# A change to a kernel

A Trainium2 kernel in raw Bass. Each change is traced through the code before it is run; then its result is given, and at the end why.

## The inputs

From the reference program:

~~~python
D_MODEL = 1024
BATCH = 1
SEQ = 512
DEPTH = 2
CTX_LEN = 256
GRID_W = 64
MIX_WIDTH = D_MODEL
GLA_HEADS = 4
GLA_DV = MIX_WIDTH // 2 // GLA_HEADS
GLA_DK = GLA_DV // 2
GLA_RANK = 16
GLA_TAU = 16.0
GLA_CHUNK = 64
GLA_K_W = GLA_HEADS * GLA_DK
GLA_V_W = GLA_HEADS * GLA_DV
FOURIER_GROUPS = 4
FOURIER_WIDTH = MIX_WIDTH // 4
CONV_GROUPS = 4
CONV_WIDTH = MIX_WIDTH - GLA_V_W - FOURIER_WIDTH
CONV_K = 3
FFN_HIDDEN = -(-8 * D_MODEL // (3 * 256)) * 256
RMS_EPS = 1e-6
N_MOD = 6
STATE_COLS = GLA_K_W + GLA_V_W + 2 * GLA_RANK
IN_COLS = STATE_COLS + GLA_K_W + GLA_V_W + FOURIER_WIDTH + 3 * CONV_WIDTH
STATE_SPLITS = [GLA_K_W, GLA_K_W + GLA_V_W, GLA_K_W + GLA_V_W + GLA_RANK]
kernel_name = "hybrid_gla_fourier_conv_dit_block"
_drawn_inputs = setup_inputs
def setup_inputs(seed: int = 0) -> dict:
    key = jax.random.key(seed)
    ks = jax.random.split(key, 24)
    f32 = jnp.float32
    D = D_MODEL
    def nrm(k, shape, scale):
        return jax.random.normal(k, shape, f32) * scale
    def gain(k, shape):
        return 1.0 + 0.05 * jax.random.normal(k, shape, f32)
    return {
        "x": nrm(ks[0], (BATCH, SEQ, D), 1.0),
        "c": nrm(ks[1], (BATCH, D), 1.0),
        "ctx": nrm(ks[2], (BATCH, CTX_LEN, D), 1.0),
        "c_ctx": nrm(ks[3], (D,), 1.0),
        "w_mod": nrm(ks[4], (DEPTH, D, N_MOD * D), 0.5 * D ** -0.5),
        "b_mod": nrm(ks[5], (DEPTH, N_MOD * D), 0.02),
        "g_mix_pre": gain(ks[6], (DEPTH, D)),
        "g_mix_post": gain(ks[7], (DEPTH, D)),
        "g_ffn_pre": gain(ks[8], (DEPTH, D)),
        "g_ffn_post": gain(ks[9], (DEPTH, D)),
        "w_in": nrm(ks[10], (DEPTH, D, IN_COLS), D ** -0.5),
        "w_dec_f": nrm(ks[11], (DEPTH, GLA_RANK, GLA_K_W), GLA_RANK ** -0.5),
        "b_dec_f": nrm(ks[12], (DEPTH, GLA_K_W), 0.1),
        "w_dec_b": nrm(ks[13], (DEPTH, GLA_RANK, GLA_K_W), GLA_RANK ** -0.5),
        "b_dec_b": nrm(ks[14], (DEPTH, GLA_K_W), 0.1),
        "gla_norm_w": gain(ks[15], (DEPTH, GLA_V_W)),
        "conv_w": nrm(ks[16], (DEPTH, CONV_K, CONV_WIDTH), CONV_K ** -0.5),
        "conv_b": nrm(ks[17], (DEPTH, CONV_WIDTH), 0.02),
        "w_out": nrm(ks[18], (DEPTH, MIX_WIDTH, D), MIX_WIDTH ** -0.5),
        "w_ffn_in": nrm(ks[19], (DEPTH, D, 2 * FFN_HIDDEN), D ** -0.5),
        "w_ffn_out": nrm(ks[20], (DEPTH, FFN_HIDDEN, D), FFN_HIDDEN ** -0.5),
    }
def setup_inputs(seed=0):
    import zlib
    import numpy as np
    out = dict(_drawn_inputs(seed))
    spreads = {}
    factors = {'ctx': 2.79,
     'c_ctx': 4.06,
     'g_mix_post': 3.214,
     'g_ffn_post': 3.18,
     'b_dec_f': 4.914,
     'b_dec_b': 4.862,
     'gla_norm_w': 5.357,
     'conv_b': 8.0}
    for name, (base, spread) in spreads.items():
        noise = np.random.default_rng([zlib.crc32(name.encode()), seed]).standard_normal(out[name].shape)
        drawn = base * np.exp(spread * noise) if base else spread * noise
        out[name] = __import__('jax').numpy.asarray(drawn.astype(out[name].dtype))
    for name, factor in factors.items():
        out[name] = (out[name] * factor).astype(out[name].dtype)
    return out
~~~

## The kernel

This version passes the check below. Parts that the changes do not touch are left out, as marked.

~~~python
from contextlib import ExitStack
import numpy as np
import concourse.bass as bass
from concourse import mybir
from concourse.alu_op_type import AluOpType as ALU
F32 = mybir.dt.float32
F32R = mybir.dt.float32r
I32 = mybir.dt.int32
ACT = mybir.ActivationFunctionType
P = 128
DEPTH, D, SEQ, CTX = 2, 1024, 512, 256
TOK = SEQ + CTX
KT = D // P
TT_ALL, TT_LAT = TOK // P, SEQ // P
HEADS, DK, DV, RANK, CHUNK = 4, 64, 128, 16, 64
HID = 2816 // P
BLOCKS = (8, 8, 6)
EPS = 1e-6
LN_SET = "natural_log_exp_and_others"
KW, VW, FW = HEADS * DK, HEADS * DV, 256
C_LR = KW + VW
C_Q = C_LR + 2 * RANK
C_R = C_Q + KW
C_F = C_R + VW
C_B, C_C, C_U = C_F + FW, C_F + 2 * FW, C_F + 3 * FW
W_IN = ([("lr", 0, C_LR)] + [("k", j, j * P) for j in range(2)] + [("v", j, KW + j * P) for j in range(4)]
        + [("r", j, C_R + j * P) for j in range(4)] + [("q", j, C_Q + j * P) for j in range(2)]
        + [("f", j, C_F + j * P) for j in range(2)] + [("c", j, C_C + j * P) for j in range(2)]
        + [("u", j, C_U + j * P) for j in range(2)] + [("b", j, C_B + j * P) for j in range(2)])
STATE_NAMES = ("lr", "k", "v")
STEPS = [(0, 4), (1, 5), (0, 5), (1, 4), (0, 0), (1, 3), (0, 1), (1, 2), (0, 2), (1, 1), (0, 3), (1, 0)]
FILLS = ((5, 5, 5, 5, 5, 5), (5, 5, 4, 4))
PB, PG, PCW, PCB, PGN, PCOLS = 0, 48, 80, 86, 88, 92
def tiles_of(L):
    return (4, 5, 0, 1, 2, 3) if L == 0 else (0, 1, 2, 3)
def fill_of(L, tt):
    sizes = FILLS[0] + FILLS[1]
    at = len(FILLS[0]) * L + tiles_of(L).index(tt)
    return sum(sizes[:at]), sizes[at]
def build_order():
    order = [("start", 0, 0, 8), ("sums", 0, 0), ("start", 0, 8, 8), ("prenorm", 0, 0)]
    mod = [16]
    def mod_one(L):
        if L == 0 and mod[0] < 48:
            order.append(("mod", 0, mod[0]))
            mod[0] += 1
    for L in range(DEPTH):
        z, t, s, d = list(range(TT_ALL)), list(range(6)), list(range(12)), list(range(12))
        for x, (name, j, _) in enumerate(W_IN):
            order.append(("proj", L, x))
            mod_one(L)
            if 1 <= x <= 3:
                order.append(("z", L, z.pop(0)))
                order.append(("z", L, z.pop(0)))
            if 4 <= x <= 8:
                order.append(("turn", L, t.pop(0)))
            if x == 4:
                mod_one(L)
                order.append(("turn", L, t.pop(0)))
            if x >= 10:
                if s:
# ... lines 62 to 64 left out
        while d:
            if s:
                order.append(("suffix", L, s.pop(0)))
            mod_one(L)
            order.append(("dstate", L, d.pop(0)))
        tiles = tiles_of(L)
        for tt in tiles:
            order.append(("four", L, tt))
            mod_one(L)
        for g in (0, 1):
            order.append(("gate", L, tiles[0], g))
        for s4 in range(5 if L == 0 else 4):
            order.append(("dft", L, s4))
            mod_one(L)
        if L == 0:
            order.append(("modend", 0))
        for a, tt in enumerate(tiles):
# ... lines 82 to 103 left out
ORDER = build_order()
def chunks_of(e):
    kind, L = e[0], e[1]
    if kind == "start":
        return [("mod", L, m) for m in range(e[2], e[2] + e[3])]
    if kind == "fill":
        m, n = fill_of(L, e[2])
        return [("mod", 1, i) for i in range(m, m + n)]
    if kind == "mod":
        return [("mod", L, e[2])]
    if kind == "proj":
        return [("in", L, W_IN[e[2]][2])]
    if kind == "dft":
        return [("dft", e[2])]
    if kind == "wout":
        return [("out", L, m) for m in range(KT)]
    if kind == "ffn_in":
        out = []
        for p in range(e[3], e[3] + BLOCKS[e[2]]):
            out += [("fin", L, p), ("fin", L, HID + p)]
        return out
    if kind == "ffn_out":
        first = sum(BLOCKS[:e[2]])
        return [("fout", L, m, first, BLOCKS[e[2]]) for m in range(KT)]
    return []
def tokens(L, name=None):
    return TOK if L == 0 or name in STATE_NAMES else SEQ
def segments(T):
    return [(0, SEQ, 0)] + ([(SEQ, TOK, 1)] if T > SEQ else [])
def norm_tokens(e):
    return TOK if e[1] == 0 or (e[0] != "postnorm" and e[2] == 0) else SEQ
class Plan:
    def __init__(self):
        self.n0, self.full, self.before, self.evac, self.acc = {}, {}, {}, {}, {}
        n, used, kinds, copies, acc = 0, dict.fromkeys(("A0", "A1", "N0", "N1", "G0", "G1"), 0), {}, {}, 0
        g = 0
        for e in ORDER:
            kind, L = e[0], e[1]
            self.n0[e] = n
            n += len(chunks_of(e))
            units = []
            if kind == "start" and e[2] == 0:
                units = ["G0"]
            elif kind == "proj":
                units = [f"A{acc % 2}"]
                self.acc[e] = acc % 2
# ... lines 150 to 186 left out
            for u in units:
                used[u] += 1
            fk = kind
            if kind in ("start", "mod", "modend", "fill", "coef", "proj", "dft", "sums", "prenorm", "wout", "ffn_in",
                        "ffn_out"):
                fk = None
            if fk:
# ... lines 194 to 197 left out
    def tile_turn(L, tt):
        return tiles_of(L).index(tt) % 2
PLAN = Plan()
N_MOD0 = 16
LOW_V = (0, 3, 5, 7)
RAW, RING = 2, 4
N_CHUNKS = PLAN.total
def bass_hybrid_block(nc: bass.Bass, stream, xT, pos_row, pos_col, cols, wdec, masks, mats, wide, x_keep, out):
    with ExitStack() as ctx:
        def sb(name, shape, dt=F32, stack=None):
            return (stack or ctx).enter_context(nc.sbuf_tensor(name, shape, dt))
        def sem(name):
            return ctx.enter_context(nc.semaphore(name))
# ... lines 211 to 222 left out
        ident = sb("ident", [P, P])
        eps = sb("eps", [P, 1])
        csil = sb("csil", [P, KT, 2])
        c4 = sb("c4", [P, KT, 4], F32R)
        modT = sb("modT", [P, 48, 2])
        coef = sb("coef", [P, DEPTH, 6, KT, 2])
        dec = sb("dec", [P, 12, 4])
        start, mix, ffn = ExitStack(), ExitStack(), ExitStack()
        with start:
            raw0 = sb("raw0", [P, N_MOD0, 1024], stack=start)
        with ffn:
            y = sb("y", [P, KT, TOK], stack=ffn)
            hidden, norm = ExitStack(), ExitStack()
            with hidden:
# ... lines 237 to 246 left out
        with mix:
# ... lines 248 to 252 left out
            S = sb("S", [P, 2, 12, 2, DV], stack=mix)
            r_s = sb("r_s", [P, 4, TOK], stack=mix)
            early, late = ExitStack(), ExitStack()
            with early:
                lrT = sb("lrT", [33, TOK], stack=early)
                eu = sb("eu", [P, 2, KW], stack=early)
                vst = sb("vst", [P, 2, TOK], stack=early)
                zs = sb("zs", [P, 2, 2 * KW], stack=early)
                cgz = sb("cgz", [P, 2, TOK], stack=early)
# ... lines 262 to 264 left out
            with late:
                E = sb("E", [P, 2, 2, 3, 2, P], stack=late)
                Pm = sb("Pm", [P, 2, 2, 2, 2, P], stack=late)
                osq = sb("osq", [P, 4 * P], stack=late)
                rb = sb("rb", [P, 2, 4, P], stack=late)
        def ps(name, n):
            return ctx.enter_context(nc.psum_tensor(name, [P, n], F32))
        A = [ps("A0", 1024), ps("A1", 1024)]
        N = ps("N", 1024)
        G = [ps("G0", 512), ps("G1", 512)]
        first_in = [sem(f"first_in{j}") for j in range(N_MOD0)]
        raw_in = [sem(f"raw_in{j}") for j in range(RAW)]
        hi_done, lo_done, chunk_used = sem("hi_done"), sem("lo_done"), sem("chunk_used")
        free = {u: sem(f"free_{u}") for u in ("A0", "A1", "N0", "N1", "G0", "G1")}
# ... lines 279 to 281 left out
        x_kept, x_back, out_sent = sem("x_kept"), sem("x_back"), sem("out_sent")
# ... lines 283 to 292 left out
            sem("ssq_ready"), sem("rstd_ready"), sem("xnew_ready"), sem("sq_ready"), sem("sq_used"))
        haff_ready, hhi_ready = sem("haff_ready"), sem("hhi_ready")
        hlo_ready_p, hlo_ready_v, yn_ready = sem("hlo_ready_p"), sem("hlo_ready_v"), sem("yn_ready")
        mod_read, coef_step = sem("mod_read"), sem("coef_step")
        ghi_ready, g_ready = sem("ghi_ready"), sem("g_ready")
        dve_step, act_step = sem("dve_step"), sem("act_step")
        def col(L, at, n=1):
            return par[:, L * PCOLS + at:L * PCOLS + at + n]
        def turn(L, tt):
            return tiles_of(L).index(tt) % 2
        def nth(L, tt):
            return 6 * L + tiles_of(L).index(tt)
        def lo_wait(eng, n):
            eng.wait_ge(lo_done, n - N_MOD0 + 1)
        def read_out(eng, e):
            for u, before in PLAN.before[e]:
                eng.wait_ge(free[u], before + 1)
        def proj(L, name, j):
            return ("proj", L, [w[:2] for w in W_IN].index((name, j)))
        def pre_no(L, which):
            return 2 * L + which
        def h_wait(eng, q, k):
            behind = sum(v < k for v in LOW_V)
            if k in LOW_V:
                eng.wait_ge(hlo_ready_v, len(LOW_V) * q + behind + 1)
            else:
                eng.wait_ge(hlo_ready_p, (KT - len(LOW_V)) * q + k - behind + 1)
        def unit_of(e):
            u = PLAN.before[e][0][0]
            return G[int(u[1])][:, :]
        def o_at(b, h):
            pr, hp = divmod(h, 2)
            return A[b][:, hp * 512 + pr * P:hp * 512 + (pr + 1) * P]
        def o_all(b, mean):
            return A[b][:, :].rearrange("p (q m r) -> p q m r", q=2, m=2)[:, :, mean, :]
        def y_all(h, tt):
            return h[:, 0:4, tt * P:(tt + 1) * P].rearrange("p (r q) t -> p q r t", q=2)
# ... lines 330 to 348 left out
            def low(n, i=None):
                at = n - N_MOD0 + 1
                pool.wait_ge(hi_done, at if i is None else 4 * i + at)
                pool.tensor_tensor(w_lo[:, n % RING, :], raw[:, n % RAW, :], w_hi[:, n % RING, :].bitcast(F32),
                                   ALU.subtract).then_inc(lo_done, 1)
            def low_until(end):
                n, rounds = done[0], (end - done[0]) // 4
                if rounds > 1:
                    with pool.Fori(0, rounds, 1) as i:
                        for j in range(4):
                            low(n + j, i)
                    n += 4 * rounds
                for m in range(n, end):
                    low(m)
                done[0] = end
# ... lines 364 to 380 left out
        def _(pe):
            def unit_free(e):
                for u, before in PLAN.before[e]:
                    if before:
                        pe.wait_ge(free[u], before)
            def split_matmul(dst, n, T, k, src, first, last):
                s, (hi, lo) = n % RING, src
                wh, wl = w_hi[:, s, k * P:(k + 1) * P], w_lo[:, s, k * P:(k + 1) * P]
                for a, b, p in ((wh, hi, 0), (wh, lo, 1), (wl, hi, 2)):
                    for t0, t1, _ in segments(T):
                        m = pe.matmul(dst[:, t0:t1], a, b[:, k, t0:t1], start=(first and p == 0), stop=(last and p == 2))
                return m
            def project(dst, n, T, src, K=KT, ready=None):
                for k in range(K):
                    if ready:
                        ready(k)
                    m = split_matmul(dst, n, T, k, src, k == 0, k == K - 1)
                m.then_inc(chunk_used, 1)
            def mod_matmul(dst, n):
                for k in range(KT):
                    for w in (w_hi, w_lo):
                        m = pe.matmul(dst, w[:, n % RING, k * P:(k + 1) * P], c4[:, k, :],
                                      start=(k == 0 and w is w_hi), stop=(k == KT - 1 and w is w_lo))
                m.then_inc(chunk_used, 1)
            H = (h_hi, h_lo)
            for e in ORDER:
                kind, L = e[0], e[1]
                n0 = PLAN.n0[e]
                if kind == "start":
                    pe.wait_ge(csil_ready, 1)
                    for m in range(e[2], e[2] + e[3]):
                        pe.wait_ge(first_in[m], 16)
                        for k in range(KT):
                            mm = pe.matmul(G[0][:, 2 * m:2 * m + 2], raw0[:, m, k * P:(k + 1) * P], csil[:, k, :],
                                           start=(k == 0), stop=(k == KT - 1))
                        mm.then_inc(chunk_used, 1)
                elif kind == "mod":
                    if e[2] == 16:
                        pe.wait_ge(c_ready, 1)
                    unit_free(e)
                    lo_wait(pe, n0)
                    mod_matmul(N[:, 4 * e[2]:4 * e[2] + 4], n0)
                elif kind == "fill":
                    b = turn(L, e[2])
                    unit_free(("o", L, e[2]))
                    for j in range(len(chunks_of(e))):
                        lo_wait(pe, n0 + j)
                        mod_matmul(A[b][:, 4 * j:4 * j + 4], n0 + j)
                elif kind == "proj":
                    name, j, _ = W_IN[e[2]]
                    unit_free(e)
                    lo_wait(pe, n0)
                    ready = (lambda k: h_wait(pe, pre_no(L, 0), k)) if e[2] == 0 else None
                    project(A[PLAN.acc[e]], n0, tokens(L, name), H, ready=ready)
                elif kind == "z":
# ... lines 436 to 440 left out
                    pe.matmul(unit_of(e), lrT[0:33, tt * P:(tt + 1) * P], wd[:, :],
                              start=True, stop=True).then_inc(full["z"], 1)
                elif kind == "turn":
                    unit_free(e)
# ... lines 445 to 447 left out
                    for tt in range(TT_ALL):
                        m = pe.transpose(G[tt // 4][:, (tt % 4) * P:(tt % 4 + 1) * P], src[:, tt * P:(tt + 1) * P], ident[:, :])
                    m.then_inc(full["turn"], 1)
                elif kind == "suffix":
                    g, tt = STEPS[e[2]]
# ... lines 453 to 483 left out
                elif kind == "dft":
# ... lines 485 to 494 left out
                    for ch in range(2):
                        dst = A[ch][:, SEQ:TOK] if ctx_part else A[ch][:, 0:SEQ]
                        for a, tt in enumerate(tts):
                            for part in range(2):
# ... lines 499 to 502 left out
                                for p, (l, r) in enumerate(((lhs[0], w_hi), (lhs[0], w_lo), (lhs[1], w_hi))):
                                    m = pe.matmul(dst, l, r[:, s, o:o + w], start=(first and p == 0), stop=(last and p == 2))
                    m.then_inc(chunk_used, 1)
                elif kind == "gate":
                    tt, g = e[2], e[3]
# ... lines 508 to 513 left out
                elif kind == "score":
                    tt = e[2]
                    b = turn(L, tt)
                    unit_free(e)
                    pe.wait_ge(qk_ready, 2 * (nth(L, tt) + 1))
                    for g in range(2):
                        for pr in range(2):
                            for hp in range(2):
                                row = slice(hp * 64, hp * 64 + 64)
                                o = hp * 512 + (g * 2 + pr) * P
                                m = pe.matmul(N[:, o:o + P], E[row, b, g, 1, pr, :], E[row, b, g, 0, pr, :], start=True, stop=True)
                    m.then_inc(full["score"], 1)
                elif kind == "o":
                    tt = e[2]
                    b = turn(L, tt)
                    unit_free(e)
                    pe.wait_ge(mod_read, nth(L, tt) + 1)
                    read_out(pe, ("score", L, tt))
                    read_out(pe, ("dstate", L, 11))
                    for h in range(HEADS):
# ... lines 534 to 543 left out
                elif kind == "msq":
                    b = turn(L, e[2])
                    pe.wait_ge(osq_ready, nth(L, e[2]) + 1)
                    for hp in range(2):
                        m = pe.matmul(A[b][:, hp * 512 + 256:hp * 512 + 512], one_v[:, :], osq[:, hp * 256:(hp + 1) * 256],
                                      start=True, stop=True)
                    m.then_inc(full["msq"], 1)
                elif kind == "wout":
                    T = tokens(L)
                    pe.wait_ge(ylo_ready, 6 * L + len(tiles_of(L)))
                    read_out(pe, ("dft", L, 0))
                    pe.wait_ge(conv_ready, 2 * (L + 1))
                    with pe.Fori(0, KT // 4, 1) as i:
                        for j in range(4):
                            pe.wait_ge(lo_done, 4 * i + (n0 + j - N_MOD0 + 1))
                            pe.wait_ge(free[f"A{j % 2}"], 2 * i + (PLAN.acc[e][j % 2] + j // 2))
                            project(A[j % 2], n0 + j, T, H)
                elif kind == "ffn_in":
                    T, nb = tokens(L), BLOCKS[e[2]]
                    tile = (lambda k: h_wait(pe, pre_no(L, 1), k)) if e[2] == 0 else None
                    with pe.Fori(0, nb // 2, 1) as i:
                        for j in range(4):
                            pe.wait_ge(lo_done, 4 * i + (n0 + j - N_MOD0 + 1))
                            pe.wait_ge(free[f"A{j % 2}"], 2 * i + (PLAN.acc[e][j % 2] + j // 2))
                            project(A[j % 2], n0 + j, T, H, ready=tile if j == 0 else None)
                elif kind == "ffn_out":
                    T = tokens(L)
                    last = 1 + HID * L + sum(BLOCKS[:e[2] + 1])
                    pe.wait_ge(g_ready, last - 1)
                    def ready(k):
                        if k == BLOCKS[e[2]] - 1:
                            pe.wait_ge(g_ready, last)
# ... lines 576 to 596 left out
        def _(act):
            steps = [0]
            def link(ins):
                steps[0] += 1
                ins.then_inc(act_step, 1)
                act.wait_ge(act_step, steps[0])
            def high(n, i=None, per=4):
                if n >= N_CHUNKS:
                    return
                r = 16 * ((n - N_MOD0) // RAW + 1)
                act.wait_ge(raw_in[n % RAW], r if i is None else (16 * per // RAW) * i + r)
                src = raw[:, n % RAW, :]
                if n >= N_MOD0 + RING:
                    act.wait_ge(chunk_used, n - RING + 1 if i is None else per * i + (n - RING + 1))
                act.activation(w_hi[:, n % RING, :], src, ACT.Copy).then_inc(hi_done, 1)
            def normalise(e, T, dst, parts, eps_col):
                for (a, b, u) in parts:
                    act.activation(dst[:, a:b], N[:, a:b], ACT.Ln, bias=eps_col).then_inc(free[u], 1)
                read_out(act, e)
                return act.activation(dst[:, 0:T], dst[:, 0:T], ACT.Exp, scale=-0.5)
# ... lines 617 to 621 left out
            for dst, src in ((mask, masks), (mat, mats), (chan, wide[:, 0:256]), (one_d, wide[:, 256:384]),
                             (one_v, wide[:, 384:512]), (ident, wide[:, 512:640])):
                act.dma_start(dst[:], src).then_inc(consts_in, 16)
            act.dma_start(wd[:, :], wdec[:, 0, :]).then_inc(wd_in, 16)
            act.wait_ge(par_in, 16)
            act.activation(csil[:, :, :], par[:, DEPTH * PCOLS:DEPTH * PCOLS + 16].rearrange("p (v k) -> p k v", v=2),
                           ACT.Silu).then_inc(csil_ready, 1)
            act.wait_ge(csil_ready, 1)
            act.activation(c4[:, :, 0:2], csil[:, :, :], ACT.Copy).then_inc(c4hi_ready, 1)
            act.preload_act_table_set(LN_SET)
            act.wait_ge(eps_set, 1)
            for e in ORDER:
                kind, L = e[0], e[1]
                n0, nc_ = PLAN.n0[e], len(chunks_of(e))
                if kind in ("mod", "fill"):
                    for j in range(nc_):
                        high(n0 + j + RING)
                elif kind == "proj":
                    name, j, _ = W_IN[e[2]]
                    T = tokens(L, name)
                    high(n0 + RING)
# ... lines 643 to 648 left out
                    src = A[PLAN.acc[e]]
                    act.wait_ge(chunk_used, n0 + 1)
                    if name == "v" and j >= 2:
                        act.wait_ge(full["turn"], 6 * L + j + 1)
                    dst = {"lr": lrT[0:32, 0:T], "k": kT[:, j % 2, 0:T], "v": vst[:, j % 2, 0:T], "q": qT[:, j % 2, 0:T],
                           "f": uF[:, j % 2, 0:T], "c": cgz[:, j % 2, 0:T], "b": bg[:, j % 2, 0:T], "r": r_s[:, j, 0:T]}[name]
# ... lines 655 to 668 left out
                elif kind == "turn":
                    j = e[2]
                    act.wait_ge(full["turn"], PLAN.full[e])
                    dst = ktok[:, :, j * P:(j + 1) * P] if j < 2 else vtok[:, :, (j - 2) * P:(j - 1) * P]
                    for half, (a, b) in enumerate(((0, 4), (4, 6))):
# ... lines 674 to 686 left out
                elif kind == "dft":
                    high(n0 + RING)
                    if e[2] == 0:
                        for j in range(2):
                            act.wait_ge(conv_f, 2 * L + j + 1)
                            act.activation(h_hi[:, 6 + j, 0:tokens(L)], bg[:, j, 0:tokens(L)], ACT.Copy).then_inc(conv_hi, 1)
                    if e[2] == (3 if L else 4):
                        act.wait_ge(chunk_used, n0 + 1)
                        for ch in range(2):
                            act.activation(h_hi[:, 4 + ch, 0:tokens(L)], A[ch][:, 0:tokens(L)], ACT.Copy).then_inc(four_hi, 1)
                elif kind == "gate":
                    tt, g = e[2], e[3]
# ... lines 699 to 701 left out
                    if nth(L, tt) - 6 * L >= 2:
                        act.wait_ge(full["o"], 6 * L + tiles_of(L).index(tt) - 1)
                    elif tiles_of(L).index(tt) == 0:
                        read_out(act, ("dstate", L, 11))
# ... lines 706 to 710 left out
                elif kind == "o":
                    b = turn(L, e[2])
                    act.wait_ge(full["o"], PLAN.full[e])
                    if tiles_of(L).index(e[2]) >= 1:
                        act.wait_ge(full["msq"], nth(L, e[2]))
                    act.activation(osq[:, :].rearrange("p (q r) -> p q r", q=2), o_all(b, 0), ACT.Square).then_inc(osq_ready, 1)
                elif kind == "msq":
# ... lines 718 to 725 left out
                    act.wait_ge(yg_ready, q + 1)
                    act.activation(y_all(h_hi, e[2]), rb[:, b, :, :].rearrange("p (q r) t -> p q r t", q=2), ACT.Copy).then_inc(yhi_ready, 1)
                elif kind == "wout":
                    act.wait_ge(ylo_ready, 6 * L + len(tiles_of(L)))
                    for k in range(0, KT, 4):
                        act.dma_start(x[:, k:k + 4, :], x_keep[:, k:k + 4, :]).then_inc(x_back, 16)
                    with act.Fori(0, KT // 4, 1) as i:
                        for j in range(4):
                            high(n0 + j + RING, i)
                elif kind == "ffn_in":
# ... lines 736 to 739 left out
                    with act.Fori(0, nb // 2, 1) as i:
                        for q in range(2):
                            c = n0 + 2 * q
                            high(c + RING, i)
                            act.wait_ge(chunk_used, 4 * i + (c + 1))
                            act.wait_ge(g_ready, 2 * i + (p0 + q + 1))
                            act.activation(sil[:, 0:T], A[0][:, 0:T], ACT.Silu).then_inc(free["A0"], 1)
                            high(c + 1 + RING, i)
                            act.wait_ge(free["A1"], 2 * i + (PLAN.acc[e][1] + q + 1))
                            act.activation(g_hi[:, bass.ds(2 * i + q, 1), 0:T], sqb[:, 0:1, 0:T], ACT.Copy).then_inc(ghi_ready, 1)
                elif kind == "ffn_out":
                    if n0 + KT + RING > N_CHUNKS:
# ... lines 752 to 757 left out
                elif kind == "postnorm":
                    T = norm_tokens(e)
# ... lines 760 to 768 left out
                elif kind == "sums":
                    T = norm_tokens(e)
# ... lines 771 to 785 left out
                elif kind == "prenorm":
                    q = pre_no(L, e[2])
                    for k in range(KT):
                        act.wait_ge(haff_ready, KT * q + k + 1)
                        T = norm_tokens(e)
# ... lines 791 to 799 left out
        def _(dve):
            steps = [0]
            def link(ins):
                steps[0] += 1
                ins.then_inc(dve_step, 1)
                dve.wait_ge(dve_step, steps[0])
            dve.memset(eps[:, :], EPS).then_inc(eps_set, 1)
            dve.memset(coef[:, 0, 0, 0, :], 0.0).then_inc(g_ready, 1)
            dve.wait_ge(c4hi_ready, 1)
            dve.tensor_tensor(c4[:, :, 2:4], csil[:, :, :], c4[:, :, 0:2].bitcast(F32), ALU.subtract).then_inc(c_ready, 1)
            def gather(L, a, b, src):
                for v in range(2):
                    m = dve.tensor_tensor(modT[:, a:b, v], src[:, :, v], col(L, PB + a, b - a), ALU.add)
                if src.shape[2] == 4:
                    link(m)
                    m = dve.tensor_tensor(modT[:, a:b, :], modT[:, a:b, :], src[:, :, 2:4], ALU.add)
                return m
            def coefficients(L, a, b):
                for w in range(a // KT, b // KT):
                    src = modT[:, w * KT:(w + 1) * KT, :]
                    for v in range(2):
                        if w % 3 == 0:
                            m = dve.tensor_copy(coef[:, L, w, :, v], src[:, :, v])
                        else:
                            gain = col(L, PG + KT * {1: 0, 2: 1, 4: 2, 5: 3}[w], KT)
                            m = dve.scalar_tensor_tensor(coef[:, L, w, :, v], src[:, :, v], 1.0 if w % 3 == 1 else 0.0,
                                                         gain, ALU.add, ALU.mult)
                m.then_inc(coef_step, 1)
            for e in ORDER:
                kind, L = e[0], e[1]
                n0 = PLAN.n0[e]
                if kind == "start" and e[2] == 0:
                    dve.wait_ge(x_in, 64)
                    for k in range(KT):
                        p = posr[:, k, :].rearrange("p (r c) -> p r c", c=1).to_broadcast([P, 8, 64]) if k < 4 else \
                            posc[:, k - 4:k - 3, :].to_broadcast([P, 8, 64])
                        xk = x[:, k, 0:SEQ].rearrange("p (r c) -> p r c", r=8)
                        dve.tensor_tensor(xk, xk, p, ALU.add).then_inc(xnew_ready, 1)
                elif kind == "start":
                    dve.wait_ge(chunk_used, N_MOD0)
                    gather(0, 0, 16, G[0][:, 0:32].rearrange("p (m v) -> p m v", v=2)).then_inc(free["G0"], 1)
                    dve.wait_ge(free["G0"], 1)
                    coefficients(0, 0, 16)
                    dve.wait_ge(coef_step, 1)
                elif kind == "modend":
                    at = [x for x in ORDER if x[0] == "mod"][-1]
                    dve.wait_ge(chunk_used, PLAN.n0[at] + 1)
                    gather(0, 16, 48, N[:, 64:192].rearrange("p (m v) -> p m v", v=4)).then_inc(free["N0"], 1)
                    dve.wait_ge(free["N0"], PLAN.before[("mod", 0, 16)][0][1] + 1)
                    coefficients(0, 16, 48)
                    dve.wait_ge(coef_step, 2)
                elif kind == "fill":
                    m, n = fill_of(L, e[2])
                    dve.wait_ge(chunk_used, n0 + n)
                    src = A[turn(L, e[2])][:, 0:4 * n].rearrange("p (m v) -> p m v", v=4)
                    gather(1, m, m + n, src).then_inc(mod_read, 1)
                elif kind == "coef":
                    dve.wait_ge(mod_read, 6 * L + len(tiles_of(L)))
                    coefficients(1, *((24, 48) if L else (0, 24)))
                    dve.wait_ge(coef_step, 3 + L)
                elif kind == "proj":
                    name, j, _ = W_IN[e[2]]
                    T = tokens(L, name)
# ... lines 863 to 867 left out
                    if name == "u":
                        read_out(dve, proj(L, "c", j))
                        dve.wait_ge(chunk_used, n0 + 1)
                        m = dve.tensor_tensor(cgz[:, j, 0:T], cgz[:, j, 0:T], A[PLAN.acc[e]][:, 0:T], ALU.mult)
                        m.then_inc(free[f"A{PLAN.acc[e]}"], 1)
# ... lines 873 to 883 left out
                elif kind == "z":
# ... lines 885 to 890 left out
                    m = dve.scalar_tensor_tensor(ls[:, tt, :], unit_of(e), 0.0, zs[:, b, :], ALU.min, ALU.subtract)
                    m.then_inc(free[PLAN.before[e][0][0]], 1)
                elif kind == "suffix":
                    g, tt = STEPS[e[2]]
# ... lines 895 to 924 left out
                elif kind == "dft":
                    T = tokens(L)
# ... lines 927 to 974 left out
                elif kind in ("wout", "ffn_out"):
                    T = tokens(L)
# ... lines 977 to 1007 left out
                            dve.tensor_tensor(sil[:, 0:T], sil[:, 0:T], A[1][:, 0:T], ALU.mult).then_inc(free["A1"], 1)
# ... lines 1009 to 1012 left out
                elif kind == "postnorm":
                    T = norm_tokens(e)
# ... lines 1015 to 1027 left out
                elif kind == "prenorm":
                    T = norm_tokens(e)
                    q = pre_no(L, e[2])
                    dve.wait_ge(rstd_ready, 2 * q + 1)
                    def low(k):
                        dve.wait_ge(hhi_ready, KT * q + k + 1)
                        for t0, t1, v in segments(T):
                            m = dve.scalar_tensor_tensor(h_lo[:, k, t0:t1], y[:, k, t0:t1], coef[:, L, 3 * e[2], k, v:v + 1],
                                                         h_hi[:, k, t0:t1].bitcast(F32), ALU.add, ALU.subtract)
                        m.then_inc(hlo_ready_v, 1)
# ... lines 1038 to 1045 left out
def stream_layout(a):
    out = np.zeros((N_CHUNKS, P, 1024), np.float32)
    ang = lambda n: 2 * np.pi * (np.outer(np.arange(n), np.arange(n)) % n) / n
    dft = {}
    for n in (SEQ, CTX):
        s = 1.0 / np.sqrt(n * 64.0)
        dft[n] = (np.cos(ang(n)) * s, -np.sin(ang(n)) * s)
    def tile(w, k0, K, m):
        return w[k0 * P:(k0 + K) * P, m:m + P].reshape(K, P, -1).transpose(1, 0, 2)
    for e in ORDER:
# ... lines 1056 to 1071 left out
def constants():
# ... lines 1073 to 1076 left out
    before, after = same & (s_ <= t_), same & (s_ >= t_)
# ... lines 1078 to 1085 left out
        chan[r, g * 64:g * 64 + 64] = np.cos(a)
        chan[r, P + g * 64:P + g * 64 + 64] = np.sin(a)
    wide = np.concatenate([chan, np.full((P, P), 1.0 / D), np.full((P, P), 1.0 / DV), np.eye(P),
                           ], 1)
    rows = SEQ // 64
    row, c = np.repeat(np.arange(rows, dtype=np.float32), 64), np.tile(np.arange(64, dtype=np.float32), rows)
    quarter = D // 4
# ... lines 1093 to 1096 left out
def feature_major(a):
    return np.ascontiguousarray(a.T.reshape(-1, P, a.shape[0]).transpose(1, 0, 2))
def kernel(**inputs):
# ... lines 1100 to 1104 left out
    masks, mats, wide, pos = constants()
    column = lambda v: v.reshape(-1, P).T
    cols = []
    for L in range(DEPTH):
# ... lines 1109 to 1112 left out
    for L in range(DEPTH):
# ... lines 1114 to 1128 left out
    args = [nc.dram_tensor(k, v.shape, _mybir.dt.from_np(v.dtype), kind="ExternalInput").ap() for k, v in arrays.items()]
    args.append(nc.dram_tensor("x_keep", (P, KT, TOK), F32, kind="Internal").ap())
    args.append(nc.dram_tensor("out_0_dram", (P, KT, SEQ), F32, kind="ExternalOutput").ap())
# ... lines 1132 to 1136 left out
~~~

## The check

Each version is built for the chip and then run in the instruction-level simulator with its race detector on. The run must end, and the outputs must be finite and agree with the reference within bounds. A version can fail by a data race, a semaphore race, a deadlock, NaN or inf, wrong values, a read of memory that it has not written, or a refusal by the build. The simulator fills memory that was never written with NaN and refuses most reads of bytes that still belong to an earlier tile.

## Change 1, to the kernel above

~~~diff
--- before.py
+++ after.py
@@ -29,7 +29,8 @@
         + [("u", j, C_U + j * P) for j in range(2)] + [("b", j, C_B + j * P) for j in range(2)])
 STATE_NAMES = ("lr", "k", "v")
 STEPS = [(0, 4), (1, 5), (0, 5), (1, 4), (0, 0), (1, 3), (0, 1), (1, 2), (0, 2), (1, 1), (0, 3), (1, 0)]
-FILLS = ((5, 5, 5, 5, 5, 5), (5, 5, 4, 4))
+MC = 66
+FILLS = ((5, 5, 5, 5, 5, 5), (5, 5, 5, 3))
 PB, PG, PCW, PCB, PGN, PCOLS = 0, 48, 80, 86, 88, 92
 def tiles_of(L):
     return (4, 5, 0, 1, 2, 3) if L == 0 else (0, 1, 2, 3)
@@ -37,25 +38,31 @@
     sizes = FILLS[0] + FILLS[1]
     at = len(FILLS[0]) * L + tiles_of(L).index(tt)
     return sum(sizes[:at]), sizes[at]
+def before_fill(L, tt):
+    return (FILLS[0] + FILLS[1])[len(FILLS[0]) * L + tiles_of(L).index(tt) - 1]
 def build_order():
     order = [("start", 0, 0, 8), ("sums", 0, 0), ("start", 0, 8, 8), ("prenorm", 0, 0)]
     mod = [16]
-    def mod_one(L):
-        if L == 0 and mod[0] < 48:
-            order.append(("mod", 0, mod[0]))
-            mod[0] += 1
+    def mods(L, n):
+        if L == 0:
+            if mod[0] > 16:
+                order.append(("mturn", 0) + before[0])
+            if mod[0] < 48:
+                before[0] = (mod[0], n)
+                order.append(("mod", 0, mod[0], n))
+                mod[0] += n
+    before = [None]
     for L in range(DEPTH):
         z, t, s, d = list(range(TT_ALL)), list(range(6)), list(range(12)), list(range(12))
         for x, (name, j, _) in enumerate(W_IN):
             order.append(("proj", L, x))
-            mod_one(L)
+            mods(L, 2 if x < 11 else 1)
             if 1 <= x <= 3:
                 order.append(("z", L, z.pop(0)))
                 order.append(("z", L, z.pop(0)))
             if 4 <= x <= 8:
                 order.append(("turn", L, t.pop(0)))
             if x == 4:
-                mod_one(L)
                 order.append(("turn", L, t.pop(0)))
             if x >= 10:
                 if s:
@@ -65,17 +72,15 @@
         while d:
             if s:
                 order.append(("suffix", L, s.pop(0)))
-            mod_one(L)
             order.append(("dstate", L, d.pop(0)))
         tiles = tiles_of(L)
         for tt in tiles:
             order.append(("four", L, tt))
-            mod_one(L)
+        mods(L, 0)
         for g in (0, 1):
             order.append(("gate", L, tiles[0], g))
         for s4 in range(5 if L == 0 else 4):
             order.append(("dft", L, s4))
-            mod_one(L)
         if L == 0:
             order.append(("modend", 0))
         for a, tt in enumerate(tiles):
@@ -110,7 +115,7 @@
         m, n = fill_of(L, e[2])
         return [("mod", 1, i) for i in range(m, m + n)]
     if kind == "mod":
-        return [("mod", L, e[2])]
+        return [("mod", L, e[2] + j) for j in range(e[3])]
     if kind == "proj":
         return [("in", L, W_IN[e[2]][2])]
     if kind == "dft":
@@ -143,7 +148,7 @@
             n += len(chunks_of(e))
             units = []
             if kind == "start" and e[2] == 0:
-                units = ["G0"]
+                units = ["G0", "A0", "A1"]
             elif kind == "proj":
                 units = [f"A{acc % 2}"]
                 self.acc[e] = acc % 2
@@ -187,7 +192,7 @@
             for u in units:
                 used[u] += 1
             fk = kind
-            if kind in ("start", "mod", "modend", "fill", "coef", "proj", "dft", "sums", "prenorm", "wout", "ffn_in",
+            if kind in ("start", "mod", "mturn", "modend", "fill", "coef", "proj", "dft", "sums", "prenorm", "wout", "ffn_in",
                         "ffn_out"):
                 fk = None
             if fk:
@@ -223,13 +228,15 @@
         ident = sb("ident", [P, P])
         eps = sb("eps", [P, 1])
         csil = sb("csil", [P, KT, 2])
-        c4 = sb("c4", [P, KT, 4], F32R)
+        c4 = sb("c4", [P, KT, MC], F32R)
+        sel = sb("sel", [4, 2])
         modT = sb("modT", [P, 48, 2])
         coef = sb("coef", [P, DEPTH, 6, KT, 2])
         dec = sb("dec", [P, 12, 4])
         start, mix, ffn = ExitStack(), ExitStack(), ExitStack()
         with start:
             raw0 = sb("raw0", [P, N_MOD0, 1024], stack=start)
+            mrow0 = sb("mrow0", [2, N_MOD0 * P], stack=start)
         with ffn:
             y = sb("y", [P, KT, TOK], stack=ffn)
             hidden, norm = ExitStack(), ExitStack()
@@ -255,6 +262,7 @@
             early, late = ExitStack(), ExitStack()
             with early:
                 lrT = sb("lrT", [33, TOK], stack=early)
+                mrow = sb("mrow", [4, 2 * P], stack=early)
                 eu = sb("eu", [P, 2, KW], stack=early)
                 vst = sb("vst", [P, 2, TOK], stack=early)
                 zs = sb("zs", [P, 2, 2 * KW], stack=early)
@@ -266,6 +274,7 @@
                 E = sb("E", [P, 2, 2, 3, 2, P], stack=late)
                 Pm = sb("Pm", [P, 2, 2, 2, 2, P], stack=late)
                 osq = sb("osq", [P, 4 * P], stack=late)
+                frow = sb("frow", [4, 5 * P], stack=late)
                 rb = sb("rb", [P, 2, 4, P], stack=late)
         def ps(name, n):
             return ctx.enter_context(nc.psum_tensor(name, [P, n], F32))
@@ -293,7 +302,8 @@
             sem("ssq_ready"), sem("rstd_ready"), sem("xnew_ready"), sem("sq_ready"), sem("sq_used"))
         haff_ready, hhi_ready = sem("haff_ready"), sem("hhi_ready")
         hlo_ready_p, hlo_ready_v, yn_ready = sem("hlo_ready_p"), sem("hlo_ready_v"), sem("yn_ready")
-        mod_read, coef_step = sem("mod_read"), sem("coef_step")
+        mod_read, coef_step, mrow_ready, mod_turned = sem("mod_read"), sem("coef_step"), sem("mrow_ready"), sem("mod_turned")
+        sel_in, c4_zero = sem("sel_in"), sem("c4_zero")
         ghi_ready, g_ready = sem("ghi_ready"), sem("g_ready")
         dve_step, act_step = sem("dve_step"), sem("act_step")
         def col(L, at, n=1):
@@ -399,9 +409,18 @@
             def mod_matmul(dst, n):
                 for k in range(KT):
                     for w in (w_hi, w_lo):
-                        m = pe.matmul(dst, w[:, n % RING, k * P:(k + 1) * P], c4[:, k, :],
+                        m = pe.matmul(dst, c4[:, k, :], w[:, n % RING, k * P:(k + 1) * P],
                                       start=(k == 0 and w is w_hi), stop=(k == KT - 1 and w is w_lo))
                 m.then_inc(chunk_used, 1)
+            def mod_turn(dst, rows, sums):
+                for j in range(rows.shape[1] // P):
+                    m = pe.matmul(dst[:, 2 * j:2 * j + 2], rows[:, j * P:(j + 1) * P], sums, start=True, stop=True)
+                return m
+            mrows = [0]
+            def mod_turn_next(dst, src, n):
+                mrows[0] += 1
+                pe.wait_ge(mrow_ready, mrows[0])
+                return mod_turn(dst, src[:, 0:n * P], sel[:, :])
             H = (h_hi, h_lo)
             for e in ORDER:
                 kind, L = e[0], e[1]
@@ -411,21 +430,38 @@
                     for m in range(e[2], e[2] + e[3]):
                         pe.wait_ge(first_in[m], 16)
                         for k in range(KT):
-                            mm = pe.matmul(G[0][:, 2 * m:2 * m + 2], raw0[:, m, k * P:(k + 1) * P], csil[:, k, :],
-                                           start=(k == 0), stop=(k == KT - 1))
+                            mm = pe.matmul(A[m // 8][0:2, (m % 8) * P:(m % 8 + 1) * P], csil[:, k, :],
+                                           raw0[:, m, k * P:(k + 1) * P], start=(k == 0), stop=(k == KT - 1))
                         mm.then_inc(chunk_used, 1)
+                    if e[2] == 0:
+                        pe.wait_ge(sel_in, 16)
+                    h = e[2] // 8
+                    pe.wait_ge(free[f"A{h}"], 1)
+                    mod_turn(G[0][:, 2 * e[2]:2 * e[2] + 16], mrow0[:, h * 1024:(h + 1) * 1024],
+                             sel[0:2, :]).then_inc(mod_turned, 1)
                 elif kind == "mod":
                     if e[2] == 16:
                         pe.wait_ge(c_ready, 1)
-                    unit_free(e)
-                    lo_wait(pe, n0)
-                    mod_matmul(N[:, 4 * e[2]:4 * e[2] + 4], n0)
+                        unit_free(e)
+                    for j in range(e[3]):
+                        lo_wait(pe, n0 + j)
+                        mod_matmul(N[0:MC, 256 + j * P:256 + (j + 1) * P], n0 + j)
+                elif kind == "mturn":
+                    mm = mod_turn_next(N[:, 2 * e[2]:2 * (e[2] + e[3])], mrow, e[3])
+                    if e[2] + e[3] == 48:
+                        mm.then_inc(mod_turned, 1)
                 elif kind == "fill":
                     b = turn(L, e[2])
                     unit_free(("o", L, e[2]))
-                    for j in range(len(chunks_of(e))):
+                    m, n = fill_of(L, e[2])
+                    if e[2] != tiles_of(L)[0]:
+                        mod_turn_next(A[b][:, 896:896 + 2 * before_fill(L, e[2])], frow, before_fill(L, e[2]))
+                    for j in range(n):
                         lo_wait(pe, n0 + j)
-                        mod_matmul(A[b][:, 4 * j:4 * j + 4], n0 + j)
+                        mod_matmul(A[b][0:MC, j * P:(j + 1) * P], n0 + j)
+                elif kind == "coef":
+                    pe.wait_ge(free["N0"], PLAN.before[("score", L, tiles_of(L)[-1])][0][1] + 1)
+                    mod_turn_next(N[:, 0:2 * FILLS[L][-1]], frow, FILLS[L][-1]).then_inc(mod_turned, 1)
                 elif kind == "proj":
                     name, j, _ = W_IN[e[2]]
                     unit_free(e)
@@ -527,7 +563,9 @@
                     tt = e[2]
                     b = turn(L, tt)
                     unit_free(e)
-                    pe.wait_ge(mod_read, nth(L, tt) + 1)
+                    pe.wait_ge(mrow_ready, mrows[0] + 1)
+                    if nth(L, tt):
+                        pe.wait_ge(mod_read, nth(L, tt))
                     read_out(pe, ("score", L, tt))
                     read_out(pe, ("dstate", L, 11))
                     for h in range(HEADS):
@@ -623,19 +661,29 @@
                              (one_v, wide[:, 384:512]), (ident, wide[:, 512:640])):
                 act.dma_start(dst[:], src).then_inc(consts_in, 16)
             act.dma_start(wd[:, :], wdec[:, 0, :]).then_inc(wd_in, 16)
+            act.dma_start(sel[:, :], wide[0:4, 640:642]).then_inc(sel_in, 16)
             act.wait_ge(par_in, 16)
             act.activation(csil[:, :, :], par[:, DEPTH * PCOLS:DEPTH * PCOLS + 16].rearrange("p (v k) -> p k v", v=2),
                            ACT.Silu).then_inc(csil_ready, 1)
             act.wait_ge(csil_ready, 1)
+            act.wait_ge(c4_zero, 1)
             act.activation(c4[:, :, 0:2], csil[:, :, :], ACT.Copy).then_inc(c4hi_ready, 1)
             act.preload_act_table_set(LN_SET)
             act.wait_ge(eps_set, 1)
             for e in ORDER:
                 kind, L = e[0], e[1]
                 n0, nc_ = PLAN.n0[e], len(chunks_of(e))
-                if kind in ("mod", "fill"):
-                    for j in range(nc_):
+                if kind == "start":
+                    h = e[2] // 8
+                    act.wait_ge(chunk_used, n0 + nc_)
+                    act.activation(mrow0[:, h * 1024:(h + 1) * 1024], A[h][0:2, :], ACT.Copy).then_inc(free[f"A{h}"], 1)
+                elif kind == "mod" or kind == "fill":
+                    for j in range(nc_ - 1):
                         high(n0 + j + RING)
+                    act.wait_ge(chunk_used, n0 + nc_)
+                    rows = N[0:4, 256:256 + nc_ * P] if kind == "mod" else A[turn(L, e[2])][0:4, 0:nc_ * P]
+                    act.activation((mrow if kind == "mod" else frow)[:, 0:nc_ * P], rows, ACT.Copy).then_inc(mrow_ready, 1)
+                    high(n0 + nc_ - 1 + RING)
                 elif kind == "proj":
                     name, j, _ = W_IN[e[2]]
                     T = tokens(L, name)
@@ -804,16 +852,16 @@
                 ins.then_inc(dve_step, 1)
                 dve.wait_ge(dve_step, steps[0])
             dve.memset(eps[:, :], EPS).then_inc(eps_set, 1)
+            dve.memset(c4[:, :, :].bitcast(F32), 0.0).then_inc(c4_zero, 1)
             dve.memset(coef[:, 0, 0, 0, :], 0.0).then_inc(g_ready, 1)
             dve.wait_ge(c4hi_ready, 1)
             dve.tensor_tensor(c4[:, :, 2:4], csil[:, :, :], c4[:, :, 0:2].bitcast(F32), ALU.subtract).then_inc(c_ready, 1)
             def gather(L, a, b, src):
+                src = src.rearrange("p (m v) -> p m v", v=2)
                 for v in range(2):
                     m = dve.tensor_tensor(modT[:, a:b, v], src[:, :, v], col(L, PB + a, b - a), ALU.add)
-                if src.shape[2] == 4:
-                    link(m)
-                    m = dve.tensor_tensor(modT[:, a:b, :], modT[:, a:b, :], src[:, :, 2:4], ALU.add)
                 return m
+            fills_before = sum(e[0] == "mod" for e in ORDER)
             def coefficients(L, a, b):
                 for w in range(a // KT, b // KT):
                     src = modT[:, w * KT:(w + 1) * KT, :]
@@ -836,24 +884,27 @@
                         xk = x[:, k, 0:SEQ].rearrange("p (r c) -> p r c", r=8)
                         dve.tensor_tensor(xk, xk, p, ALU.add).then_inc(xnew_ready, 1)
                 elif kind == "start":
-                    dve.wait_ge(chunk_used, N_MOD0)
-                    gather(0, 0, 16, G[0][:, 0:32].rearrange("p (m v) -> p m v", v=2)).then_inc(free["G0"], 1)
+                    dve.wait_ge(mod_turned, 2)
+                    gather(0, 0, 16, G[0][:, 0:32]).then_inc(free["G0"], 1)
                     dve.wait_ge(free["G0"], 1)
                     coefficients(0, 0, 16)
                     dve.wait_ge(coef_step, 1)
                 elif kind == "modend":
-                    at = [x for x in ORDER if x[0] == "mod"][-1]
-                    dve.wait_ge(chunk_used, PLAN.n0[at] + 1)
-                    gather(0, 16, 48, N[:, 64:192].rearrange("p (m v) -> p m v", v=4)).then_inc(free["N0"], 1)
-                    dve.wait_ge(free["N0"], PLAN.before[("mod", 0, 16)][0][1] + 1)
+                    dve.wait_ge(mod_turned, 3)
+                    gather(0, 16, 48, N[:, 32:96]).then_inc(free["N0"], 1)
+                    dve.wait_ge(free["N0"], PLAN.before[("mod", 0, 16, 2)][0][1] + 1)
                     coefficients(0, 16, 48)
                     dve.wait_ge(coef_step, 2)
                 elif kind == "fill":
                     m, n = fill_of(L, e[2])
-                    dve.wait_ge(chunk_used, n0 + n)
-                    src = A[turn(L, e[2])][:, 0:4 * n].rearrange("p (m v) -> p m v", v=4)
-                    gather(1, m, m + n, src).then_inc(mod_read, 1)
+                    dve.wait_ge(mrow_ready, fills_before + nth(L, e[2]) + 1)
+                    if e[2] != tiles_of(L)[0]:
+                        p = before_fill(L, e[2])
+                        gather(1, m - p, m, A[turn(L, e[2])][:, 896:896 + 2 * p]).then_inc(mod_read, 1)
                 elif kind == "coef":
+                    m, n = fill_of(L, tiles_of(L)[-1])
+                    dve.wait_ge(mod_turned, 4 + L)
+                    gather(1, m, m + n, N[:, 0:2 * n]).then_inc(mod_read, 1)
                     dve.wait_ge(mod_read, 6 * L + len(tiles_of(L)))
                     coefficients(1, *((24, 48) if L else (0, 24)))
                     dve.wait_ge(coef_step, 3 + L)
@@ -1086,7 +1137,7 @@
         chan[r, g * 64:g * 64 + 64] = np.cos(a)
         chan[r, P + g * 64:P + g * 64 + 64] = np.sin(a)
     wide = np.concatenate([chan, np.full((P, P), 1.0 / D), np.full((P, P), 1.0 / DV), np.eye(P),
-                           ], 1)
+                           np.tile(np.eye(2), (64, 1))], 1)
     rows = SEQ // 64
     row, c = np.repeat(np.arange(rows, dtype=np.float32), 64), np.tile(np.arange(64, dtype=np.float32), rows)
     quarter = D // 4
~~~

### Trace

1. The hunks in order:
- `MC`, `FILLS`: row count 66; last fill 3.
- `before_fill`, `mods`, `mturn`: mods become groups of 2 or 1 chunks, each turned one event later.
- `chunks_of`, Plan: multi-chunk mods; start takes G0, A0, A1.
- SBUF: `c4` widened to 66 columns; `sel`, `mrow0` (start), `mrow` (early), `frow` (late) added.
- Semaphores: `mrow_ready`, `mod_turned`, `sel_in`, `c4_zero`.
- PE: operands swapped in start, mod and fill; small turn matmuls; turn in `coef`; new waits in `o`.
- ACT: `sel` DMA, wait on `c4_zero`, row copies.
- DVE: `c4` memset, gathers of turned pairs, new wait counts.
- Host: two columns of stacked 2x2 identities in `wide`.

2. Do the mods reach 48 exactly? `W_IN` has 1+2+4+4+2+2+2+2+2 = 21 entries. x=0..10 gives 22 chunks, 16 to 38; x=11..20 gives 10, to 48. There are 21 mod events. A mturn precedes each but the first, and `mods(L, 0)` appends the last, (47,1). That is 21 turns, the last with 47+1 == 48, so it increments `mod_turned`. Layer 1 appends none. `before` is bound before the first call. Fills sum 30+18 = 48.

3. Arithmetic of the swap. `pe.matmul(dst, c4[:, k, :], w...)` gives [66,128] with K=128: rows 0,1 from the high parts of c, rows 2,3 from the low, rows 4..65 zero. The turn has stationary `rows[:, j*P:(j+1)*P]` [4,128] and moving `sel` [4,2], giving [128,2]. `np.tile(np.eye(2), (64, 1))` sends rows 0,2 to column 0 and 1,3 to column 1: high plus low per v. Start uses 2 rows and `sel[0:2]`. The gather's (m v) layout with v=2 matches. The removed second add is replaced by this sum.

4. PSUM columns. A mod writes N columns 256..383 and 384..511, bank 0; turned pairs go to 32..95, also bank 0. Could `start=True` destroy a pair? The Trainium skill's PSUM page says the flag clears written bits, not bytes, over the bank and quadrants. No accumulation group is open across another: each mod chunk runs its 16 matmuls consecutively. Start fills A0 and A1 with eight 128-column pieces, four per bank. A fill uses 0..639 and pairs at 896..905; piece 4 is at 512..639, so none crosses a bank.

5. Mod handshake, first trip: mod chunks 16,17, at `n0` = 17. PE waits `c_ready`, `unit_free` and `lo_done`; ACT waits `chunk_used` 19, copies `N[0:4, 256:512]`, and increments `mrow_ready` to 1. PE then does proj 1, and mturn waits 1 before touching bank 0. Middle trip, event 11: the turn waits 11. Last: the turn waits 21. Does ACT overwrite `mrow` under a turn? Its next copy waits on a chunk count carried by a later matmul, and matmuls complete in program order. `unit_free` only at chunk 16 suffices, because N0 is held until modend, which waits `mod_turned` 3. Bank 0 thus has no ACT/PE overlap.

6. Ring progress with the added ACT wait. For five-chunk fills ACT issues `high(n0+4)` .. `high(n0+7)`, then waits `chunk_used >= n0+5`. Chunk n0+4 needs only the first of those, which needs `chunk_used >= n0+1`. For a one-chunk mod, high(n0) was issued earlier. No cycle appears. The Pool loop calling `low_until` is left out.

7. Startup. DVE zeroes `c4`, ACT waits `c4_zero` and writes columns 0:2, DVE waits `c4hi_ready` and writes 2:4; PE's `c_ready` covers all three writers. PE start 0 waits first_in and csil, reaches `chunk_used` 8; ACT copies, free A0 = 1; PE turns, `mod_turned` 1. The second half gives free A1 = 1 and `mod_turned` 2, then DVE gathers G0. Plan counts one use of each A, so the first projs wait 1. `sel` is waited at 16 before its first use. The counts agree.

8. Fill counts. `fills_before` = 21. nth=0: ACT makes `mrow_ready` 22, and `o` waits mrows+1 = 22. nth=1: PE waits 22, turns `frow` into A1[896:906], writes new rows; ACT gives 23; DVE waits 23, gathers, `mod_read` 1; `o` waits 23 and 1. ACT and DVE read A1 one after the other, and `o` writes only after both. nth=5 ends with `mod_read` 5 and 27 rows. Coef 0 turns the 27th, `mod_turned` 4, `mod_read` 6. Layer 1: nth=6 waits 28 and `mod_read` 6; nth=9 yields 9; coef 1 uses `mod_turned` 5, `mod_read` 10, m=45, n=3. All match.

9. Can coef's N columns 0..9 collide? PE waits N0's release by the last score, so earlier readers have finished. DVE's gather adds no N0 release, so is a later PE write ordered after it? If coef precedes `wout`, DVE gathers before evacuating `wout`, on which the next norm sums depend. The placement lies in omitted `build_order` lines, so this rests on unseen text.

10. Aliases. The late region puts E at 0..12287, Pm to 20479, osq to 22527, `frow` at 22528..25087. In early, `mrow` is 3072..4095, inside E for b=0, g=1. E values come after PE's gate matmuls, which follow the final mturn. `frow` lies over early buffers whose declarations are omitted; ACT's first write there follows `conv_f` waits and all dft chunks. Layer 1's early writes from projections follow coef's PE read. `mrow0` spans 65536..73727 beyond raw0; PE reads it before `mod_turned` 2, after which DVE makes the coefficients prenorm needs. Other occupants are unseen. Growth is small (`c4` +1984 bytes, `mrow0` 8 KiB in the start region, `mrow` 1 KiB, `frow` 2.5 KiB), and no total can be formed.

11. Operand legality. Outputs are fp32 on partitions from 0; ACT and DVE each read one PSUM tensor; stationary width 66 fits 128; moving width is 128 or 2. The memset writes zero through an fp32 view of an F32R tensor. The Trainium skill does not say whether a builder demands an F32R-typed writer; zero is exact in either form.

12. Weighing. No certain fault was found. The riskiest new access is DVE's coef read of N[:, 0:2n], closed before by `mod_turned` 4+L and, on the next write, by the DVE chain through `wout` if coef stands there. Next are the enlarged aliases and the F32R zero padding. The forecast is a pass, with residual chance of a race or a build refusal.

Verdict before the run: it passes the check (chance of passing: 75 in 100).

### Result

The version failed with a data race.

~~~text
RaceCondition: Single-core race (core 0)
WRITE(x) without proper synchronization with prior op READ(frow) which is PE instruction #2704, but this WRITE is only synchronized with PE instructions through #2703. The current op is SDMA packets on HWDGE queue of Activation (qActDynamicHW) engines 0,1,2,3,4,5,6,7,8,9,10,11,12,13,14,15 (#16 on engine 0).
Prior Instruction I-3371 :  PE Matmult wait:S[mrow_ready]>=27 out=[dt.float32@N_set:[[1024, 128], [1, 2]]] in=[dt.float32@sel_set:[[2, 4], [1, 2]], dt.float32@frow_set:[[640, 4], [1, 128]]] start_tensor_calc=True stop_tensor_calc=True tile_size=(32, 128) tile_position=(0, 0) 
Current Instruction I-8206 : ACT DMACopy out=[dt.float32@x_set+3072:[[6144, 128], [1, 3072]]] in=[dt.float32@x_keep_set+3072:[[6144, 128], [1, 3072]]] queue=qActDynamicHW mode=Copy oob_is_err=True cce_op=AluOpType.bypass single_packet=False ant_dge_precooked=True  update:S[x_back]+=16
~~~

## Trying a fix

The message names a WRITE of x by the Activation-queue DMA at offset 3072, hence the k = 4 half, and a READ of frow by PE #2704, whose wait is mrow_ready >= 27. The 27th row copy is layer 0's last fill (21 mods plus 6 fills), so the reader is the new coef turn. In wout, ACT waits only for ylo_ready before restoring x. That covers PE through #2703, likely the last msq, and not the turn directly behind it. Change 1 placed frow in late, whose bytes x reuses, and made PE read it in coef. DVE waits for mod_turned there, but ACT does not. The repair can make ACT wait for count 4 + L before either DMA, in both layers. Waiting there keeps the layout and PE order unchanged.

~~~diff
--- before.py
+++ after.py
@@ -776,4 +776,5 @@
                 elif kind == "wout":
                     act.wait_ge(ylo_ready, 6 * L + len(tiles_of(L)))
+                    act.wait_ge(mod_turned, 4 + L)
                     for k in range(0, KT, 4):
                         act.dma_start(x[:, k:k + 4, :], x_keep[:, k:k + 4, :]).then_inc(x_back, 16)
~~~

PE increments mod_turned on the last coef matmul, after three earlier increments in layer 0 and four before layer 1's coef. Waiting for 4 or 5 therefore orders every frow read before the DMAs. The adjacent numbers #2703 and #2704 indicate that coef precedes wout on PE, so no cycle should appear. No space is added. The remaining risk is a later alias or layer 1 hazard that this first race hid. Chance of passing: 84 in 100.

The patched version passed the check.

The run confirms that waiting for `mod_turned` 4 + L closes the reported race and builds no cycle, in both layers; the patched version was not run on a chip. It cures the fault. ACT gives up starting either reload before the `coef` turn ends. The link of #2703 to the last "msq" and the place of `coef` before `wout` in `ORDER` rest on left-out lines. Placing `frow` outside the bytes of `x` could also serve; it was not tried.

## Why change 1 failed

The rule, from code and message, is that a DMA reload of a reused buffer must be ordered after the last compute read of its bytes on every engine. The Trainium skill's TensorE page has matmuls complete in program order, so the increment on the last turn matmul covers all the reads. Before the change, `coef` had no PE work and read no `late` buffer.

A chip would be exposed too: its engines synchronise only through semaphores. Actual damage depends on timing.

The trace in hindsight. Step 10 went wrong. It placed `frow` at bytes 22528..25087 and tested it against the early buffers and "Layer 1's early writes", then closed with "Other occupants are unseen". The only later writers that it checked after the new PE read in `coef` were those layer 1 projections; it did not look for a nearer writer of those bytes. The printed ACT "wout" branch shows it: the reload of `x` from `x_keep`, while the names of the pair `x_kept`/`x_back` suggest that its storage is lent out meanwhile. The declaration of `x` is left out; that `frow` lies in its bytes is shown by the message.

Step 9 followed the same `coef` turn for its N columns only, not for its SBUF operand. Its own doubt was about later N writers; no message reports them, and the patched version passes with that code as it was. Step 8's count of 27 was right. Step 12 called the `coef` read of N the riskiest new access and forecast a pass; the fault lay in the `frow` read of the same turn.

To carry over. When a scratch buffer is added to a reused region, or its last read moves to a later event, find the next writer of those bytes, DMA reloads included, and check that its waits cover that new read rather than the older end of the phase.
